# A change to a kernel

A Trainium2 kernel in raw Bass. Each change is traced through the code before it is run; then its result is given, and at the end why.

## The inputs

From the reference program:

~~~python
D_MODEL = 2048
BATCH = 1
SEQ = 256
DEPTH = 2
HEAD_DIM = 128
ATTN_HEADS = 12
ATTN_WIDTH = ATTN_HEADS * HEAD_DIM
DILATION_PATTERNS = ((128, 1), (512, 4), (2048, 16))
ATTN_BLOCK = 128
CONV_WIDTH = 1536
CONV_KERNEL = 3
RET_HEADS = 12
RET_HEAD_DIM = 128
RET_WIDTH = RET_HEADS * RET_HEAD_DIM
RET_CHUNK = 128
ROPE_BASE = 10000.0
NORM_EPS = 1e-6
IN_WIDTHS = (ATTN_WIDTH, ATTN_WIDTH, ATTN_WIDTH, ATTN_WIDTH,
             CONV_WIDTH, CONV_WIDTH, CONV_WIDTH, CONV_WIDTH,
             RET_WIDTH, RET_WIDTH, RET_WIDTH, RET_WIDTH,
             D_MODEL, D_MODEL, D_MODEL)
N_IN = sum(IN_WIDTHS)
kernel_name = "hybrid_dilated_conv_retention_gated_merge"
_drawn_inputs = setup_inputs
def setup_inputs(seed: int = 0) -> dict:
    key = jax.random.key(seed)
    ks = jax.random.split(key, 11)
    f32 = jnp.float32
    x = jax.random.normal(ks[0], (BATCH, SEQ, D_MODEL), f32)
    pre_norm_g = 1.0 + 0.1 * jax.random.normal(ks[1], (DEPTH, D_MODEL), f32)
    post_norm_g = 1.0 + 0.1 * jax.random.normal(ks[2], (DEPTH, D_MODEL), f32)
    w_in = jax.random.normal(ks[3], (DEPTH, D_MODEL, N_IN), f32) * (D_MODEL ** -0.5)
    conv_w = jax.random.normal(ks[4], (DEPTH, CONV_KERNEL, CONV_WIDTH), f32) * (CONV_KERNEL ** -0.5)
    conv_b = 0.02 * jax.random.normal(ks[5], (DEPTH, CONV_WIDTH), f32)
    w_branch_a = jax.random.normal(ks[6], (DEPTH, ATTN_WIDTH, D_MODEL), f32) * (ATTN_WIDTH ** -0.5)
    w_branch_c = jax.random.normal(ks[7], (DEPTH, CONV_WIDTH, D_MODEL), f32) * (CONV_WIDTH ** -0.5)
    w_branch_r = jax.random.normal(ks[8], (DEPTH, RET_WIDTH, D_MODEL), f32) * (RET_WIDTH ** -0.5)
    w_out = jax.random.normal(ks[9], (DEPTH, D_MODEL, D_MODEL), f32) * (D_MODEL ** -0.5)
    return {"x": x, "pre_norm_g": pre_norm_g, "post_norm_g": post_norm_g, "w_in": w_in,
            "conv_w": conv_w, "conv_b": conv_b, "w_branch_a": w_branch_a,
            "w_branch_c": w_branch_c, "w_branch_r": w_branch_r, "w_out": w_out}
def setup_inputs(seed=0):
    import zlib
    import numpy as np
    out = dict(_drawn_inputs(seed))
    spreads = {}
    factors = {'conv_b': 3.398}
    for name, (base, spread) in spreads.items():
        noise = np.random.default_rng([zlib.crc32(name.encode()), seed]).standard_normal(out[name].shape)
        drawn = base * np.exp(spread * noise) if base else spread * noise
        out[name] = __import__('jax').numpy.asarray(drawn.astype(out[name].dtype))
    for name, factor in factors.items():
        out[name] = (out[name] * factor).astype(out[name].dtype)
    return out
~~~

## The kernel

This version passes the check below. Parts that the changes do not touch are left out, as marked.

~~~python
import math
from contextlib import ExitStack
import numpy as np
import concourse.bass as bass
from concourse import mybir
F32 = mybir.dt.float32
F32R = mybir.dt.float32r
ALU = mybir.AluOpType
ACT = mybir.ActivationFunctionType
AX_X = mybir.AxisListType.X
P = 128
DEPTH = 2
D_MODEL = 2048
SEQ = 256
TILES = SEQ // P
WIDTH = 1536
HEADS = WIDTH // P
DILATIONS = ((128, 1), (512, 4), (2048, 16))
ROPE_BASE = 10000.0
EPS = 1e-6
COLS = 512
HPB = COLS // P
GROUPS = WIDTH // COLS
OUT_BLOCKS = D_MODEL // COLS
KT = D_MODEL // P
KT_MIX = WIDTH // P
CHUNK = 4
HALF = 2
RAW_SLOTS = 4
SPLIT_SLOTS = 4
SIDE_BANKS = 4
MIXERS = ("attention", "conv", "retention")
SECTION = {"attention": {"q": 0, "k": 1, "v": 2, "z": 3},
           "conv": {"u": 4, "b": 5, "c": 6, "z": 7},
           "retention": {"q": 8, "k": 9, "v": 10, "z": 11}}
ROLES = {"attention": "vqkz", "conv": "ucbz", "retention": "vqkz"}
GATES_AT = 12 * GROUPS
STEPS = {"attention": TILES + TILES + HPB + HPB + HPB // 2 + TILES,
         "conv": TILES + TILES,
         "retention": TILES + TILES + HPB + HPB // 2 + TILES}
X_STEPS = TILES * KT // HPB
MERGE_STEPS = TILES * OUT_BLOCKS
CONST_PARTS = (("ident", P), ("log_count", 3 * P), ("causal", 3 * P), ("cos", TILES * 64),
               ("sin", TILES * 64), ("neg_sin", TILES * 64), ("gamma_q", TILES * HEADS),
               ("gamma_v", TILES * HEADS))
CONST_AT, CONST_COLS = {}, 0
# ... lines 47 to 49 left out
PARAM_COLS = KT + 4 * KT_MIX
# ... lines 51 to 64 left out
BLOCKS = layer_blocks()
NBLOCKS = len(BLOCKS)
FIRST_HALF = [0]
for _b in BLOCKS:
    FIRST_HALF.append(FIRST_HALF[-1] + _b[2] // HALF)
HALVES = FIRST_HALF[-1]
CHUNKS = HALVES * HALF // CHUNK
BLOCK_OF = [n for n, _b in enumerate(BLOCKS) for _ in range(_b[2] // HALF)]
PER_BLOCK_GROUP = len(ROLES["attention"])
MIXER_BLOCKS = PER_BLOCK_GROUP * GROUPS + 2 * OUT_BLOCKS
AHEAD = SPLIT_SLOTS
def first_block(mixer, g):
    return MIXER_BLOCKS * MIXERS.index(mixer) + PER_BLOCK_GROUP * g
def step0(mixer, g):
    before = X_STEPS
    for m in MIXERS[:MIXERS.index(mixer)]:
        before += GROUPS * STEPS[m]
    return before + g * STEPS[mixer]
MERGE_STEP0 = step0("retention", GROUPS)
SIDE_STEPS = MERGE_STEP0 + MERGE_STEPS
assert NBLOCKS % 2 == 0 and SIDE_STEPS % SIDE_BANKS == 0
assert HALVES % SPLIT_SLOTS == 0 and CHUNKS % RAW_SLOTS == 0
B = KT // HALF
def due(table, offset=0):
    out = {}
    for mixer, whats in table.items():
        for g in range(GROUPS):
            for what, at in whats:
                out.setdefault(FIRST_HALF[first_block(mixer, g)] + at + offset, []).append((what, mixer, g))
    return out
PE_DUE = due({
# ... lines 96 to 100 left out
ACT_DUE = due({
# ... lines 102 to 105 left out
DVE_DUE = due({
# ... lines 107 to 111 left out
EVICT_DUE = {FIRST_HALF[n + 1] - 1 + AHEAD: n for n in range(NBLOCKS)}
MERGE_BLOCK0 = first_block("retention", GROUPS) + OUT_BLOCKS
MERGE_DUE = {FIRST_HALF[MERGE_BLOCK0 + j + 1] + 2: j for j in range(OUT_BLOCKS)}
MERGE_DRAIN_DUE = {h + AHEAD: j for h, j in MERGE_DUE.items()}
def build(nc, x, w_in, w_attention, w_conv, w_retention, w_out, post_g, params, consts, out):
# ... lines 117 to 123 left out
    x_rows = x.rearrange("(t p) d -> p t d", p=P)
    out_rows = out.rearrange("(t p) d -> p t d", p=P)
    with ExitStack() as ctx:
        def sb(name, shape, dt=F32):
            return ctx.enter_context(nc.sbuf_tensor(name, shape, dt))
        def sem(name):
            return ctx.enter_context(nc.semaphore(name))
# ... lines 131 to 133 left out
        hT_lead = sb("hT_lead", [P, KT, SEQ], F32R)
        hT_trail = sb("hT_trail", [P, KT, SEQ], F32R)
        oT_lead = sb("oT_lead", [P, KT_MIX, SEQ], F32R)
        oT_trail = sb("oT_trail", [P, KT_MIX, SEQ], F32R)
        merged = sb("merged", [P, TILES, D_MODEL])
        gates = sb("gates", [P, TILES, D_MODEL])
        post_gain = sb("post_gain", [P, D_MODEL])
        v_sb = sb("v_sb", [P, TILES, COLS])
        q_sb = sb("q_sb", [P, TILES, COLS])
        k_sb = sb("k_sb", [P, TILES, COLS])
        z_sb = sb("z_sb", [P, TILES, COLS])
# ... lines 145 to 149 left out
        par = sb("par", [P, PARAM_COLS])
        cst = sb("cst", [P, CONST_COLS])
        stat = sb("stat", [P, 64])
        exponent = sb("exponent", [P, 8])
        ps = [ctx.enter_context(nc.psum_tensor(f"ps{i}", [P, COLS], F32)) for i in range(8)]
        def const(name):
            a, b = CONST_AT[name]
            return cst[:, a:b]
        ident = const("ident")
        gamma_q = const("gamma_q").rearrange("p (h t) -> p h t", t=TILES)
        gamma_v = const("gamma_v").rearrange("p (h t) -> p h t", t=TILES)
        rope = {n: const(n).rearrange("p (t f) -> p t f", t=TILES) for n in ("cos", "sin", "neg_sin")}
        pre_gain = par[:, 0:KT]
        tap = [par[:, KT + i * KT_MIX:KT + (i + 1) * KT_MIX] for i in range(3)]
        conv_bias = par[:, KT + 3 * KT_MIX:KT + 4 * KT_MIX]
        x_ssq, x_rstd = stat[:, 0:2], stat[:, 2:4]
        y_ssq, y_sum, y_rstd = stat[:, 4:12], stat[:, 12:14], stat[:, 14:16]
# ... lines 167 to 169 left out
        work2 = work[:, 0:2 * COLS].rearrange("p (s c) -> p s c", s=2)
# ... lines 171 to 174 left out
        half_done = sem("half_done")
        evicted = [sem(f"evicted{i}") for i in range(2)]
        side_ready = sem("side_ready")
        drained = [sem(f"drained{i}") for i in range(SIDE_BANKS)]
        loads_in = sem("loads_in")
        zeroed = sem("zeroed")
        params_in = sem("params_in")
        x_new = sem("x_new")
        x_squared = sem("x_squared")
        x_mean = sem("x_mean")
        x_rstd_ready = sem("x_rstd_ready")
        xn_ready = sem("xn_ready")
        x_lead = sem("x_lead")
        x_trail = sem("x_trail")
        sig_ready = sem("sig_ready")
# ... lines 190 to 209 left out
        residual_out = sem("residual_out")
        sp_passed = sem("sp_passed")
        pool_passed = sem("pool_passed")
        def chunk_landed(l, i):
            return raw_in[i % RAW_SLOTS], l * (16 * CHUNKS // RAW_SLOTS) + 16 * (i // RAW_SLOTS + 1)
        def done_half(l, h):
            return half_done, l * HALVES + (SPLIT_SLOTS + h + 1)
        def done_block(l, n):
            return done_half(l, FIRST_HALF[n + 1] - 1)
        def moved_out(l, n):
            return evicted[n % 2], l * (TILES * NBLOCKS // 2) + TILES * (n // 2 + 2)
        def bank_free(l, n):
            return evicted[n % 2], l * (TILES * NBLOCKS // 2) + TILES * (n // 2 + 1)
        def step_ready(l, m):
            return side_ready, l * SIDE_STEPS + (m + 1)
        def step_drained(l, m):
            return drained[m % SIDE_BANKS], l * (SIDE_STEPS // SIDE_BANKS) + (m // SIDE_BANKS + 2)
        def side_bank_free(l, m):
            return drained[m % SIDE_BANKS], l * (SIDE_STEPS // SIDE_BANKS) + (m // SIDE_BANKS + 1)
        def count(semaphore, per_layer):
            return lambda l, n: (semaphore, l * per_layer + n)
# ... lines 231 to 235 left out
        def lead_no(mixer, g, t):
            return TILES * group_no[mixer, g] + t + 1
        def merge_lead_no(j, t):
            return TILES * 3 * GROUPS + TILES * j + t + 1
        def bank(n, t):
            return ps[2 * (n % 2) + t]
        def side(m):
            return ps[4 + m % SIDE_BANKS]
        def tok(t):
            return slice(t * P, (t + 1) * P)
        def head(h):
            return slice(h * P, (h + 1) * P)
        def heads4(ap):
            return ap.rearrange("p (h c) -> p h c", h=HPB)
        block = ctx.enter_context(nc.Block())
        @block.sync
        def _(sp):
            sp.dma_start(gates[:, :, :], x_rows).then_inc(loads_in, 16)
            sp.dma_start(cst[:, :], consts).then_inc(loads_in, 16)
            with sp.Fori(0, DEPTH) as l:
                for n, (name, col, tiles, _what) in enumerate(BLOCKS):
                    for c in range(tiles // CHUNK):
                        i = FIRST_HALF[n] * HALF // CHUNK + c
                        sp.wait_ge(trail_ready, l * HALVES + (2 * i + 2))
                        sp.sem_inc(sp_passed, 1)
                        sp.dma_start(
                            raw[:, i % RAW_SLOTS, :].rearrange("p (k n) -> p k n", k=CHUNK),
                            weights[name][:, bass.ds(l * tiles + c * CHUNK, CHUNK), col:col + COLS],
                        ).then_inc(raw_in[i % RAW_SLOTS], 16)
        @block.gpsimd
        def _(pool):
            def wait(semaphore, value):
                pool.wait_ge(semaphore, value)
                pool.sem_inc(pool_passed, 1)
            def rstd(src, mean_sem, mean_value, dst, width, n):
                pool.tensor_scalar(dst, src, 1.0 / width, EPS, ALU.mult, ALU.add).then_inc(mean_sem, 1)
                pool.wait_ge(mean_sem, mean_value)
                return pool.tensor_tensor(dst, dst, exponent[:, 0:n], ALU.pow)
            pool.memset(exponent[:, :], -0.5).then_inc(zeroed, 1)
            pool.memset(prodT[:, :, 0:2], 0.0).then_inc(zeroed, 1)
            pool.wait_ge(zeroed, 2)
            pool.dma_start(out, x).then_inc(residual_out, 16)
            with pool.Fori(0, DEPTH) as l:
                wait(x_new, l * TILES + TILES)
                pool.dma_start(par[:, :], params[:, bass.ds(l * PARAM_COLS, PARAM_COLS)]).then_inc(params_in, 16)
                pool.dma_start(post_gain[:, :], post_g[bass.ds(l, 1), :].to_broadcast((P, D_MODEL))).then_inc(params_in, 16)
                wait(x_squared, l * TILES + TILES)
                rstd(x_ssq, x_mean, l + 1, x_rstd, D_MODEL, 2).then_inc(x_rstd_ready, 1)
                for g in range(GROUPS):
                    wait(o_ssq_ready, l * GROUPS + (g + 1))
                    rstd(o_ssq, o_mean, l * GROUPS + (g + 1), o_rstd, P, 8).then_inc(o_rstd_ready, 1)
                wait(*merged_tiles(l, 2 * TILES * OUT_BLOCKS))
                wait(residual_out, l * 16 + 16)
                pool.dma_start(gates[:, :, :], out_rows).then_inc(residual_in, 16)
                wait(y_sum_ready, l + 1)
                rstd(y_sum, y_mean, l + 1, y_rstd, D_MODEL, 2).then_inc(y_rstd_ready, 1)
                wait(x_new, l * TILES + 2 * TILES)
                pool.dma_start(out_rows, gates[:, :, :]).then_inc(residual_out, 16)
            pool.wait_ge(residual_out, 16 * (DEPTH + 1))
        @block.tensor
        def _(pe):
            def transposes(l, m, sources):
                pe.wait_ge(*side_bank_free(l, m))
                for i, s in enumerate(sources):
                    last = pe.transpose(side(m)[:, head(i)], s, ident)
                last.then_inc(side_ready, 1)
# ... lines 302 to 366 left out
            def wait_stationary(l, n, k):
                kind, mixer, _role, j = BLOCKS[n][3]
                if n == 0 and k == 0:
                    pe.wait_ge(x_trail, l * X_STEPS + X_STEPS)
                elif kind == "branch" and j == 0 and k == 0:
                    if mixer == "conv":
                        pe.wait_ge(conv_trail, l * (TILES * GROUPS) + TILES * GROUPS)
                    else:
                        s = step0(mixer, GROUPS - 1) + STEPS[mixer] - TILES
                        for t in range(TILES):
                            pe.wait_ge(*step_drained(l, s + t))
                elif kind == "out" and j == 0 and k % HPB == 0:
                    for t in range(TILES):
                        pe.wait_ge(*step_drained(l, MERGE_STEP0 + TILES * (k // HPB) + t))
            def multiply(l, h):
                n = BLOCK_OF[h]
                kind = BLOCKS[n][3][0]
                lead, trail = (oT_lead, oT_trail) if kind == "branch" else (hT_lead, hT_trail)
                slot = h % SPLIT_SLOTS
                k0 = HALF * (h - FIRST_HALF[n])
                wait_stationary(l, n, k0)
                if k0 == 0:
                    pe.wait_ge(*bank_free(l, n))
                pe.wait_ge(trail_ready, l * HALVES + (2 * RAW_SLOTS + h + 1))
                for i in range(HALF):
                    k = k0 + i
                    wl = w_lead[:, slot, i * COLS:(i + 1) * COLS]
                    wt = w_trail[:, slot, i * COLS:(i + 1) * COLS]
                    for t in range(TILES):
                        acc = bank(n, t)[:, :]
                        pe.matmul(acc, lead[:, k, tok(t)], wl, start=(k == 0), stop=False)
                        pe.matmul(acc, lead[:, k, tok(t)], wt, start=False, stop=False)
                        last = pe.matmul(acc, trail[:, k, tok(t)], wl, start=False,
                                         stop=(k == BLOCKS[n][2] - 1))
                last.then_inc(half_done, 1)
            pe.wait_ge(loads_in, 32)
            with pe.Fori(0, DEPTH) as l:
                for m in range(X_STEPS):
                    t, c = divmod(m, KT // HPB)
                    pe.wait_ge(xn_ready, l * TILES + (t + 1))
                    transposes(l, m, [merged[:, t, head(HPB * c + i)] for i in range(HPB)])
                for h in range(HALVES):
                    multiply(l, h)
                    for what, mixer, g in PE_DUE.get(h, []):
                        side_steps(l, what, mixer, g)
                    if h in MERGE_DUE:
                        j = MERGE_DUE[h]
                        pe.wait_ge(*merged_tiles(l, TILES * (OUT_BLOCKS + j + 1)))
                        for t in range(TILES):
                            transposes(l, MERGE_STEP0 + TILES * j + t,
                                       [merged[:, t, head(HPB * j + i)] for i in range(HPB)])
        @block.scalar
        def _(act):
            def split_lead(l, h):
                i = h * HALF // CHUNK
                part = (h * HALF % CHUNK) * COLS
                if part == 0:
                    act.wait_ge(*chunk_landed(l, i))
                act.wait_ge(half_done, l * HALVES + (h + 1))
                act.activation(w_lead[:, h % SPLIT_SLOTS, :], raw[:, i % RAW_SLOTS, part:part + HALF * COLS],
                               ACT.Copy).then_inc(lead_ready, 1)
            def evict(l, n):
                kind, mixer, role, j = BLOCKS[n][3]
                if kind == "mix":
                    copy_to = {("attention", "v"): v_sb, ("attention", "q"): q_sb, ("attention", "k"): k_sb,
                               ("conv", "u"): v_sb, ("conv", "b"): k_sb}.get((mixer, role))
                    if copy_to is not None:
                        act.wait_ge(*done_block(l, n))
                        for t in range(TILES):
                            act.activation(copy_to[:, t, :], bank(n, t)[:, :], ACT.Copy).then_inc(evicted[n % 2], 1)
                    elif role == "z":
                        act.wait_ge(*done_block(l, n))
                        for t in range(TILES):
                            act.activation(z_sb[:, t, :], bank(n, t)[:, :], ACT.Sigmoid).then_inc(sig_ready, 1)
                elif kind == "gate":
                    act.wait_ge(*done_block(l, n))
                    if mixer == MIXERS[0] and j == 0:
                        act.wait_ge(residual_out, l * 16 + 16)
                    for t in range(TILES):
                        act.activation(gates[:, t, COLS * j:COLS * (j + 1)], bank(n, t)[:, :],
                                       ACT.Sigmoid).then_inc(evicted[n % 2], 1)
                elif kind == "out":
                    act.wait_ge(*done_block(l, n))
                    for t in range(TILES):
                        act.activation(z_sb[:, t, :], bank(n, t)[:, :], ACT.Square,
                                       accum_out=y_ssq[:, OUT_BLOCKS * t + j:OUT_BLOCKS * t + j + 1]).then_inc(y_squared, 1)
            def lead_of_step(l, s, dst):
                act.wait_ge(*step_ready(l, s))
                act.activation(dst, heads4(side(s)[:, :]), ACT.Copy).then_inc(out_lead, 1)
            def side_work(l, what, mixer, g):
# ... lines 457 to 483 left out
                elif what == "out":
                    s0 = m + STEPS[mixer] - TILES
                    for t in range(TILES):
                        dst = oT_lead[:, HPB * g:HPB * (g + 1), tok(t)]
                        if mixer == "conv":
                            act.wait_ge(*step_drained(l, s0 + t))
                            act.activation(dst, heads4(work2[:, t, :]), ACT.Copy).then_inc(out_lead, 1)
                        else:
                            lead_of_step(l, s0 + t, dst)
            act.wait_ge(loads_in, 32)
            with act.Fori(0, DEPTH) as l:
                for t in range(TILES):
                    act.wait_ge(x_new, l * TILES + TILES)
                    act.activation(merged[:, t, :], gates[:, t, :], ACT.Square,
                                   accum_out=x_ssq[:, t:t + 1]).then_inc(x_squared, 1)
                for m in range(X_STEPS):
                    t, c = divmod(m, KT // HPB)
                    act.wait_ge(*step_drained(l, m))
                    act.activation(hT_lead[:, HPB * c:HPB * (c + 1), tok(t)], heads4(work2[:, m % 2, :]),
                                   ACT.Copy).then_inc(x_lead, 1)
                for h in range(HALVES + AHEAD):
                    if h < HALVES:
                        split_lead(l, h)
                    if h in EVICT_DUE:
# ... lines 508 to 515 left out
        def _(dve):
            def split_trail(l, h):
                i = h * HALF // CHUNK
                part = (h * HALF % CHUNK) * COLS
                s = h % SPLIT_SLOTS
                dve.wait_ge(lead_ready, l * HALVES + (h + 1))
                dve.tensor_tensor(w_trail[:, s, :], raw[:, i % RAW_SLOTS, part:part + HALF * COLS],
                                  w_lead[:, s, :].bitcast(F32), ALU.subtract).then_inc(trail_ready, 1)
            def rotate(l, n, g, role):
                dst = q_sb if role == "q" else k_sb
                dve.wait_ge(*done_block(l, n))
                for t in range(TILES):
                    src = bank(n, t)[:, :].rearrange("p (h s f) -> p h s f", h=HPB, s=2)
                    cos_part = work2[:, 0, :].rearrange("p (h s f) -> p h s f", h=HPB, s=2)
                    sin_part = work2[:, 1, :].rearrange("p (h s f) -> p h s f", h=HPB, s=2)
                    if t > 0:
                        dve.wait_ge(*rotated_tiles(l, TILES * (2 * g + "qk".index(role)) + t))
                    for s in range(2):
                        table = rope["neg_sin" if s == 0 else "sin"][:, t, :]
                        dve.tensor_tensor(sin_part[:, :, s, :], src[:, :, 1 - s, :],
                                          table.unsqueeze(1).to_broadcast((P, HPB, 64)), ALU.mult)
                    cos = rope["cos"][:, t, :].unsqueeze(1).unsqueeze(1).to_broadcast((P, HPB, 2, 64))
                    dve.tensor_tensor(cos_part, src, cos, ALU.mult).then_inc(evicted[n % 2], 1)
                    dve.wait_ge(evicted[n % 2], l * (TILES * NBLOCKS // 2) + (TILES * (n // 2 + 1) + t + 1))
                    dve.tensor_tensor(dst[:, t, :], work2[:, 0, :], work2[:, 1, :], ALU.add).then_inc(rotated, 1)
            def evict(l, n):
                kind, mixer, role, j = BLOCKS[n][3]
                if kind == "mix" and role == "z":
                    for t in range(TILES):
                        dve.wait_ge(*sig_tiles(l, TILES * group_no[mixer, j] + t + 1))
                        dve.tensor_tensor(z_sb[:, t, :], bank(n, t)[:, :], z_sb[:, t, :],
                                          ALU.mult).then_inc(evicted[n % 2], 1)
                elif kind == "mix" and mixer == "retention" and role in "qk":
                    rotate(l, n, j, role)
                elif kind == "mix" and mixer == "retention":
                    dve.wait_ge(*done_block(l, n))
                    for t in range(TILES):
                        gv = gamma_v[:, HPB * j:HPB * (j + 1), t].unsqueeze(2).to_broadcast((P, HPB, P))
                        dve.tensor_tensor(heads4(v_sb[:, t, :]), heads4(bank(n, t)[:, :]), gv,
                                          ALU.mult).then_inc(evicted[n % 2], 1)
                elif kind == "mix" and role == "c":
                    dve.wait_ge(*moved_out(l, n - 1))
                    dve.wait_ge(*done_block(l, n))
                    for t in range(TILES):
                        dve.tensor_tensor(q_sb[:, t, :], bank(n, t)[:, :], v_sb[:, t, :],
                                          ALU.mult).then_inc(evicted[n % 2], 1)
                elif kind == "branch":
                    b = MIXERS.index(mixer)
                    cols = slice(COLS * j, COLS * (j + 1))
                    dve.wait_ge(*moved_out(l, n - OUT_BLOCKS))
                    dve.wait_ge(*done_block(l, n))
                    for t in range(TILES):
                        dst = merged if b == 0 else gates
                        dve.tensor_tensor(dst[:, t, cols], bank(n, t)[:, :], gates[:, t, cols],
                                          ALU.mult).then_inc(evicted[n % 2], 1)
                    if b > 0:
                        dve.wait_ge(*moved_out(l, n))
                        for t in range(TILES):
                            dve.tensor_tensor(merged[:, t, cols], merged[:, t, cols], gates[:, t, cols],
                                              ALU.add).then_inc(merged_ready, 1)
                elif kind == "out":
                    if j == 0:
                        dve.wait_ge(*step_ready(l, MERGE_STEP0 + MERGE_STEPS - 1))
                        dve.wait_ge(params_in, l * 32 + 32)
                    for t in range(TILES):
                        dve.wait_ge(y_squared, l * (TILES * OUT_BLOCKS) + (TILES * j + t + 1))
                        dve.tensor_tensor(merged[:, t, COLS * j:COLS * (j + 1)], bank(n, t)[:, :],
                                          post_gain[:, COLS * j:COLS * (j + 1)], ALU.mult).then_inc(evicted[n % 2], 1)
            def trail_of_step(l, s, lead_count, lead, dst):
                dve.wait_ge(*lead_steps(l, lead_count))
                dve.tensor_tensor(dst, heads4(side(s)[:, :]), lead.bitcast(F32),
                                  ALU.subtract).then_inc(drained[s % SIDE_BANKS], 1)
            def side_work(l, what, mixer, g):
# ... lines 589 to 654 left out
                elif what in ("conv0", "conv1", "conv2"):
                    i = int(what[-1])
                    if i == 0:
                        for t in range(TILES):
                            dve.wait_ge(*step_drained(l, m + t))
                        dve.wait_ge(params_in, l * 32 + 32)
                    for c in range(HPB):
# ... lines 662 to 671 left out
                elif what == "out":
# ... lines 673 to 681 left out
                    for t in range(TILES):
                        lead = oT_lead[:, HPB * g:HPB * (g + 1), tok(t)]
                        dst = oT_trail[:, HPB * g:HPB * (g + 1), tok(t)]
                        if mixer == "conv":
                            dve.wait_ge(*lead_steps(l, lead_no(mixer, g, t)))
                            dve.tensor_tensor(dst, heads4(work2[:, t, :]), lead.bitcast(F32),
                                              ALU.subtract).then_inc(conv_trail, 1)
                        else:
                            trail_of_step(l, s0 + t, lead_no(mixer, g, t), lead, dst)
            def x_trail_of(l, m):
                t, c = divmod(m, KT // HPB)
                dve.wait_ge(x_lead, l * X_STEPS + (m + 1))
                dve.tensor_tensor(hT_trail[:, HPB * c:HPB * (c + 1), tok(t)], heads4(work2[:, m % 2, :]),
                                  hT_lead[:, HPB * c:HPB * (c + 1), tok(t)].bitcast(F32),
                                  ALU.subtract).then_inc(x_trail, 1)
# ... lines 697 to 702 left out
            dve.wait_ge(loads_in, 32)
            dve.wait_ge(zeroed, 2)
            dve.sem_inc(x_new, TILES)
            with dve.Fori(0, DEPTH) as l:
                dve.wait_ge(x_rstd_ready, l + 1)
                for t in range(TILES):
                    dve.tensor_scalar(merged[:, t, :], gates[:, t, :], x_rstd[:, t:t + 1], None,
                                      ALU.mult).then_inc(xn_ready, 1)
                dve.wait_ge(params_in, l * 32 + 32)
                for m in range(X_STEPS):
                    t, c = divmod(m, KT // HPB)
                    if m >= 2:
                        dve.wait_ge(x_trail, l * X_STEPS + (m - 1))
                    dve.wait_ge(*step_ready(l, m))
                    gain = pre_gain[:, HPB * c:HPB * (c + 1)].unsqueeze(2).to_broadcast((P, HPB, P))
                    dve.tensor_tensor(heads4(work2[:, m % 2, :]), heads4(side(m)[:, :]), gain,
                                      ALU.mult).then_inc(drained[m % SIDE_BANKS], 1)
                    if m >= 1:
                        x_trail_of(l, m - 1)
                x_trail_of(l, X_STEPS - 1)
                for h in range(HALVES + AHEAD):
                    if h < HALVES:
                        split_trail(l, h)
                    if h in EVICT_DUE:
# ... lines 727 to 735 left out
                dve.tensor_reduce(y_sum, y_ssq.rearrange("p (t j) -> p t j", t=TILES), AX_X,
                                  ALU.add).then_inc(y_sum_ready, 1)
                dve.wait_ge(residual_in, l * 16 + 16)
                dve.wait_ge(y_rstd_ready, l + 1)
                for t in range(TILES):
                    dve.scalar_tensor_tensor(gates[:, t, :], merged[:, t, :], y_rstd[:, t:t + 1],
                                             gates[:, t, :], ALU.mult, ALU.add).then_inc(x_new, 1)
def constants():
    tq, tk = np.arange(SEQ)[:, None], np.arange(SEQ)[None, :]
    held = np.zeros((SEQ, SEQ))
    for window, dil in DILATIONS:
        held += (tq >= tk) & ((tq - tk) % dil == 0) & (tq - tk <= window)
    log_count = np.where(held > 0, np.log(np.maximum(held, 1.0)), -1e30)
    causal = (tk >= tq).astype(np.float64)
    parts = {
        "ident": np.eye(P),
        "log_count": np.concatenate([log_count[:P, :P], log_count[P:, :]], 1),
        "causal": np.concatenate([causal[:P, :], causal[P:, P:]], 1),
    }
    half = P // 2
    freq = (np.float32(ROPE_BASE) ** (-np.arange(half, dtype=np.float32) / np.float32(half))).astype(np.float32)
    angle = (np.arange(SEQ, dtype=np.float32)[:, None] * freq[None, :]).astype(np.float64)
    by_tile = lambda a: a.reshape(TILES, P, -1).transpose(1, 0, 2).reshape(P, -1)
    parts["cos"], parts["sin"] = by_tile(np.cos(angle)), by_tile(np.sin(angle))
    parts["neg_sin"] = -parts["sin"]
    log_gamma = np.log1p(-np.exp2(-5.0 - np.arange(HEADS)))
    decay = np.arange(SEQ).reshape(TILES, P).T[:, None, :] * log_gamma[None, :, None]
    parts["gamma_q"] = np.exp(decay).reshape(P, -1)
    parts["gamma_v"] = (np.exp(-decay) * P ** -0.5).reshape(P, -1)
    return np.concatenate([parts[n] for n, _ in CONST_PARTS], 1).astype(np.float32)
def kernel(x, pre_norm_g, post_norm_g, w_in, conv_w, conv_b, w_branch_a, w_branch_c, w_branch_r, w_out):
    import concourse.bacc as bacc
    from concourse.bass_utils import run_bass_kernel_spmd
    def by_channel(a):
        a = np.asarray(a)
        return a.reshape(DEPTH, -1, P).transpose(2, 0, 1)
    params = np.concatenate([by_channel(pre_norm_g), by_channel(conv_w), by_channel(conv_b)], 2)
# ... lines 773 to 781 left out
    aps = [nc.dram_tensor(k, v.shape, mybir.dt.from_np(v.dtype), kind="ExternalInput").ap()
           for k, v in arrays.items()]
    out = nc.dram_tensor("out", (SEQ, D_MODEL), F32, kind="ExternalOutput").ap()
# ... lines 785 to 788 left out
~~~

## The check

Each version is built for the chip and then run in the instruction-level simulator with its race detector on. The run must end, and the outputs must be finite and agree with the reference within bounds. A version can fail by a data race, a semaphore race, a deadlock, NaN or inf, wrong values, a read of memory that it has not written, or a refusal by the build. The simulator fills memory that was never written with NaN and refuses most reads of bytes that still belong to an earlier tile.

## Change 1, to the kernel above

~~~diff
--- before.py
+++ after.py
@@ -73,6 +73,7 @@
 PER_BLOCK_GROUP = len(ROLES["attention"])
 MIXER_BLOCKS = PER_BLOCK_GROUP * GROUPS + 2 * OUT_BLOCKS
 AHEAD = SPLIT_SLOTS
+X_AHEAD = 4
 def first_block(mixer, g):
     return MIXER_BLOCKS * MIXERS.index(mixer) + PER_BLOCK_GROUP * g
 def step0(mixer, g):
@@ -147,9 +148,10 @@
         prodT = sb("prodT", [P, HPB, 2 + SEQ])
         probs = sb("probs", [P, HPB, 3 * P])
         probsT = sb("probsT", [P, HPB, 3 * P])
+        par_all = sb("par_all", [P, DEPTH * PARAM_COLS])
         par = sb("par", [P, PARAM_COLS])
         cst = sb("cst", [P, CONST_COLS])
-        stat = sb("stat", [P, 64])
+        stat = sb("stat", [P, 72])
         exponent = sb("exponent", [P, 8])
         ps = [ctx.enter_context(nc.psum_tensor(f"ps{i}", [P, COLS], F32)) for i in range(8)]
         def const(name):
@@ -162,7 +164,7 @@
         pre_gain = par[:, 0:KT]
         tap = [par[:, KT + i * KT_MIX:KT + (i + 1) * KT_MIX] for i in range(3)]
         conv_bias = par[:, KT + 3 * KT_MIX:KT + 4 * KT_MIX]
-        x_ssq, x_rstd = stat[:, 0:2], stat[:, 2:4]
+        x_ssq, x_sum, x_rstd = stat[:, 56:64], stat[:, 0:2], stat[:, 2:4]
         y_ssq, y_sum, y_rstd = stat[:, 4:12], stat[:, 12:14], stat[:, 14:16]
         neg_max, row_sum, row_inv = stat[:, 16:24], stat[:, 24:32], stat[:, 32:40]
         o_ssq, o_rstd = stat[:, 40:48], stat[:, 48:56]
@@ -176,16 +178,18 @@
         evicted = [sem(f"evicted{i}") for i in range(2)]
         side_ready = sem("side_ready")
         drained = [sem(f"drained{i}") for i in range(SIDE_BANKS)]
-        loads_in = sem("loads_in")
+        ident_in = sem("ident_in")
+        tables_in = sem("tables_in")
+        x_in = [sem(f"x_in{j}") for j in range(OUT_BLOCKS)]
         zeroed = sem("zeroed")
-        params_in = sem("params_in")
+        par_ready = sem("par_ready")
+        post_gain_in = sem("post_gain_in")
         x_new = sem("x_new")
         x_squared = sem("x_squared")
+        x_sum_ready = sem("x_sum_ready")
         x_mean = sem("x_mean")
         x_rstd_ready = sem("x_rstd_ready")
-        xn_ready = sem("xn_ready")
         x_lead = sem("x_lead")
-        x_trail = sem("x_trail")
         sig_ready = sem("sig_ready")
         rotated = sem("rotated")
         maxes = sem("maxes")
@@ -250,8 +254,8 @@
         block = ctx.enter_context(nc.Block())
         @block.sync
         def _(sp):
-            sp.dma_start(gates[:, :, :], x_rows).then_inc(loads_in, 16)
-            sp.dma_start(cst[:, :], consts).then_inc(loads_in, 16)
+            sp.dma_start(ident, consts[:, 0:P]).then_inc(ident_in, 16)
+            sp.dma_start(gates[:, :, 0:COLS], x_rows[:, :, 0:COLS]).then_inc(x_in[0], 16)
             with sp.Fori(0, DEPTH) as l:
                 for n, (name, col, tiles, _what) in enumerate(BLOCKS):
                     for c in range(tiles // CHUNK):
@@ -271,27 +275,30 @@
                 pool.tensor_scalar(dst, src, 1.0 / width, EPS, ALU.mult, ALU.add).then_inc(mean_sem, 1)
                 pool.wait_ge(mean_sem, mean_value)
                 return pool.tensor_tensor(dst, dst, exponent[:, 0:n], ALU.pow)
+            pool.dma_start(par_all[:, :], params).then_inc(tables_in, 16)
+            pool.dma_start(cst[:, P:], consts[:, P:]).then_inc(tables_in, 16)
             pool.memset(exponent[:, :], -0.5).then_inc(zeroed, 1)
             pool.memset(prodT[:, :, 0:2], 0.0).then_inc(zeroed, 1)
             pool.wait_ge(zeroed, 2)
+            pool.wait_ge(half_done, SPLIT_SLOTS + 2 * B)
             pool.dma_start(out, x).then_inc(residual_out, 16)
             with pool.Fori(0, DEPTH) as l:
-                wait(x_new, l * TILES + TILES)
-                pool.dma_start(par[:, :], params[:, bass.ds(l * PARAM_COLS, PARAM_COLS)]).then_inc(params_in, 16)
-                pool.dma_start(post_gain[:, :], post_g[bass.ds(l, 1), :].to_broadcast((P, D_MODEL))).then_inc(params_in, 16)
-                wait(x_squared, l * TILES + TILES)
-                rstd(x_ssq, x_mean, l + 1, x_rstd, D_MODEL, 2).then_inc(x_rstd_ready, 1)
+                wait(x_sum_ready, l + 1)
+                rstd(x_sum, x_mean, l + 1, x_rstd, D_MODEL, 2).then_inc(x_rstd_ready, 1)
+                pool.dma_start(post_gain[:, :], post_g[bass.ds(l, 1), :].to_broadcast((P, D_MODEL))).then_inc(post_gain_in, 16)
                 for g in range(GROUPS):
                     wait(o_ssq_ready, l * GROUPS + (g + 1))
                     rstd(o_ssq, o_mean, l * GROUPS + (g + 1), o_rstd, P, 8).then_inc(o_rstd_ready, 1)
                 wait(*merged_tiles(l, 2 * TILES * OUT_BLOCKS))
-                wait(residual_out, l * 16 + 16)
+                wait(residual_out, l * (16 * OUT_BLOCKS) + 16)
                 pool.dma_start(gates[:, :, :], out_rows).then_inc(residual_in, 16)
                 wait(y_sum_ready, l + 1)
                 rstd(y_sum, y_mean, l + 1, y_rstd, D_MODEL, 2).then_inc(y_rstd_ready, 1)
-                wait(x_new, l * TILES + 2 * TILES)
-                pool.dma_start(out_rows, gates[:, :, :]).then_inc(residual_out, 16)
-            pool.wait_ge(residual_out, 16 * (DEPTH + 1))
+                for j in range(OUT_BLOCKS):
+                    cols = slice(COLS * j, COLS * (j + 1))
+                    wait(x_new, l * X_STEPS + (X_STEPS + TILES * (j + 1)))
+                    pool.dma_start(out_rows[:, :, cols], gates[:, :, cols]).then_inc(residual_out, 16)
+            pool.wait_ge(residual_out, 16 * (DEPTH * OUT_BLOCKS + 1))
         @block.tensor
         def _(pe):
             def transposes(l, m, sources):
@@ -366,8 +373,9 @@
                         transposes(l, s0 + t, [z_sb[:, t, head(h)] for h in range(HPB)])
             def wait_stationary(l, n, k):
                 kind, mixer, _role, j = BLOCKS[n][3]
-                if n == 0 and k == 0:
-                    pe.wait_ge(x_trail, l * X_STEPS + X_STEPS)
+                if n == 0 and k % HPB == 0:
+                    for t in range(TILES):
+                        pe.wait_ge(*step_drained(l, TILES * (k // HPB) + t))
                 elif kind == "branch" and j == 0 and k == 0:
                     if mixer == "conv":
                         pe.wait_ge(conv_trail, l * (TILES * GROUPS) + TILES * GROUPS)
@@ -399,14 +407,18 @@
                         last = pe.matmul(acc, trail[:, k, tok(t)], wl, start=False,
                                          stop=(k == BLOCKS[n][2] - 1))
                 last.then_inc(half_done, 1)
-            pe.wait_ge(loads_in, 32)
+            def x_steps(l, first, last):
+                for m in range(first, last):
+                    j, t = divmod(m, TILES)
+                    pe.wait_ge(x_new, l * X_STEPS + (m + 1))
+                    transposes(l, m, [gates[:, t, head(HPB * j + i)] for i in range(HPB)])
+            pe.wait_ge(ident_in, 16)
             with pe.Fori(0, DEPTH) as l:
-                for m in range(X_STEPS):
-                    t, c = divmod(m, KT // HPB)
-                    pe.wait_ge(xn_ready, l * TILES + (t + 1))
-                    transposes(l, m, [merged[:, t, head(HPB * c + i)] for i in range(HPB)])
+                x_steps(l, 0, SIDE_BANKS)
                 for h in range(HALVES):
                     multiply(l, h)
+                    if h % 2 == 1 and SIDE_BANKS + h < X_STEPS:
+                        x_steps(l, SIDE_BANKS + h - 1, SIDE_BANKS + h + 1)
                     for what, mixer, g in PE_DUE.get(h, []):
                         side_steps(l, what, mixer, g)
                     if h in MERGE_DUE:
@@ -427,24 +439,28 @@
                                ACT.Copy).then_inc(lead_ready, 1)
             def evict(l, n):
                 kind, mixer, role, j = BLOCKS[n][3]
+                if n == 0:
+                    act.wait_ge(x_rstd_ready, l + 1)
                 if kind == "mix":
                     copy_to = {("attention", "v"): v_sb, ("attention", "q"): q_sb, ("attention", "k"): k_sb,
                                ("conv", "u"): v_sb, ("conv", "b"): k_sb}.get((mixer, role))
                     if copy_to is not None:
                         act.wait_ge(*done_block(l, n))
                         for t in range(TILES):
-                            act.activation(copy_to[:, t, :], bank(n, t)[:, :], ACT.Copy).then_inc(evicted[n % 2], 1)
+                            act.activation(copy_to[:, t, :], bank(n, t)[:, :], ACT.Copy,
+                                           scale=x_rstd[:, t:t + 1]).then_inc(evicted[n % 2], 1)
                     elif role == "z":
                         act.wait_ge(*done_block(l, n))
                         for t in range(TILES):
-                            act.activation(z_sb[:, t, :], bank(n, t)[:, :], ACT.Sigmoid).then_inc(sig_ready, 1)
+                            act.activation(z_sb[:, t, :], bank(n, t)[:, :], ACT.Sigmoid,
+                                           scale=x_rstd[:, t:t + 1]).then_inc(sig_ready, 1)
                 elif kind == "gate":
                     act.wait_ge(*done_block(l, n))
                     if mixer == MIXERS[0] and j == 0:
-                        act.wait_ge(residual_out, l * 16 + 16)
+                        act.wait_ge(residual_out, l * (16 * OUT_BLOCKS) + 16)
                     for t in range(TILES):
                         act.activation(gates[:, t, COLS * j:COLS * (j + 1)], bank(n, t)[:, :],
-                                       ACT.Sigmoid).then_inc(evicted[n % 2], 1)
+                                       ACT.Sigmoid, scale=x_rstd[:, t:t + 1]).then_inc(evicted[n % 2], 1)
                 elif kind == "out":
                     act.wait_ge(*done_block(l, n))
                     for t in range(TILES):
@@ -490,20 +506,36 @@
                             act.activation(dst, heads4(work2[:, t, :]), ACT.Copy).then_inc(out_lead, 1)
                         else:
                             lead_of_step(l, s0 + t, dst)
-            act.wait_ge(loads_in, 32)
+            def x_lead_of(l, m):
+                j, t = divmod(m, TILES)
+                act.wait_ge(*step_ready(l, m))
+                for i in range(HPB):
+                    k = HPB * j + i
+                    last = act.activation(hT_lead[:, k, tok(t)], side(m)[:, head(i)], ACT.Copy,
+                                          scale=pre_gain[:, k:k + 1])
+                last.then_inc(x_lead, 1)
+            for j in range(1, OUT_BLOCKS):
+                cols = slice(COLS * j, COLS * (j + 1))
+                act.dma_start(gates[:, :, cols], x_rows[:, :, cols]).then_inc(x_in[j], 16)
             with act.Fori(0, DEPTH) as l:
-                for t in range(TILES):
-                    act.wait_ge(x_new, l * TILES + TILES)
-                    act.activation(merged[:, t, :], gates[:, t, :], ACT.Square,
-                                   accum_out=x_ssq[:, t:t + 1]).then_inc(x_squared, 1)
-                for m in range(X_STEPS):
-                    t, c = divmod(m, KT // HPB)
-                    act.wait_ge(*step_drained(l, m))
-                    act.activation(hT_lead[:, HPB * c:HPB * (c + 1), tok(t)], heads4(work2[:, m % 2, :]),
-                                   ACT.Copy).then_inc(x_lead, 1)
-                for h in range(HALVES + AHEAD):
+                split_lead(l, 0)
+                act.wait_ge(par_ready, l + 1)
+                for j in range(OUT_BLOCKS):
+                    for t in range(TILES):
+                        x_lead_of(l, TILES * j + t)
+                    if j + 1 < X_AHEAD:
+                        split_lead(l, j + 1)
+                for h in range(X_AHEAD, HALVES + AHEAD):
                     if h < HALVES:
                         split_lead(l, h)
+                    if h - X_AHEAD < OUT_BLOCKS:
+                        j = h - X_AHEAD
+                        cols = slice(COLS * j, COLS * (j + 1))
+                        for t in range(TILES):
+                            act.wait_ge(x_new, l * X_STEPS + X_STEPS)
+                            c = OUT_BLOCKS * t + j
+                            act.activation(merged[:, t, cols], gates[:, t, cols], ACT.Square,
+                                           accum_out=x_ssq[:, c:c + 1]).then_inc(x_squared, 1)
                     if h in EVICT_DUE:
                         evict(l, EVICT_DUE[h])
                     for what, mixer, g in ACT_DUE.get(h, []):
@@ -526,39 +558,44 @@
                 dve.wait_ge(*done_block(l, n))
                 for t in range(TILES):
                     src = bank(n, t)[:, :].rearrange("p (h s f) -> p h s f", h=HPB, s=2)
-                    cos_part = work2[:, 0, :].rearrange("p (h s f) -> p h s f", h=HPB, s=2)
                     sin_part = work2[:, 1, :].rearrange("p (h s f) -> p h s f", h=HPB, s=2)
                     if t > 0:
                         dve.wait_ge(*rotated_tiles(l, TILES * (2 * g + "qk".index(role)) + t))
                     for s in range(2):
                         table = rope["neg_sin" if s == 0 else "sin"][:, t, :]
-                        dve.tensor_tensor(sin_part[:, :, s, :], src[:, :, 1 - s, :],
-                                          table.unsqueeze(1).to_broadcast((P, HPB, 64)), ALU.mult)
-                    cos = rope["cos"][:, t, :].unsqueeze(1).unsqueeze(1).to_broadcast((P, HPB, 2, 64))
-                    dve.tensor_tensor(cos_part, src, cos, ALU.mult).then_inc(evicted[n % 2], 1)
+                        dve.scalar_tensor_tensor(sin_part[:, :, s, :], src[:, :, 1 - s, :], x_rstd[:, t:t + 1],
+                                                 table.unsqueeze(1).to_broadcast((P, HPB, 64)),
+                                                 ALU.mult, ALU.mult)
+                    cos = rope["cos"][:, t, :].unsqueeze(1).to_broadcast((P, 2 * HPB, 64))
+                    dve.scalar_tensor_tensor(
+                        work2[:, 0, :].rearrange("p (h f) -> p h f", f=64),
+                        bank(n, t)[:, :].rearrange("p (h f) -> p h f", f=64), x_rstd[:, t:t + 1], cos,
+                        ALU.mult, ALU.mult).then_inc(evicted[n % 2], 1)
                     dve.wait_ge(evicted[n % 2], l * (TILES * NBLOCKS // 2) + (TILES * (n // 2 + 1) + t + 1))
                     dve.tensor_tensor(dst[:, t, :], work2[:, 0, :], work2[:, 1, :], ALU.add).then_inc(rotated, 1)
             def evict(l, n):
                 kind, mixer, role, j = BLOCKS[n][3]
+                if n == 0:
+                    dve.wait_ge(x_rstd_ready, l + 1)
                 if kind == "mix" and role == "z":
                     for t in range(TILES):
                         dve.wait_ge(*sig_tiles(l, TILES * group_no[mixer, j] + t + 1))
-                        dve.tensor_tensor(z_sb[:, t, :], bank(n, t)[:, :], z_sb[:, t, :],
-                                          ALU.mult).then_inc(evicted[n % 2], 1)
+                        dve.scalar_tensor_tensor(z_sb[:, t, :], bank(n, t)[:, :], x_rstd[:, t:t + 1],
+                                                 z_sb[:, t, :], ALU.mult, ALU.mult).then_inc(evicted[n % 2], 1)
                 elif kind == "mix" and mixer == "retention" and role in "qk":
                     rotate(l, n, j, role)
                 elif kind == "mix" and mixer == "retention":
                     dve.wait_ge(*done_block(l, n))
                     for t in range(TILES):
                         gv = gamma_v[:, HPB * j:HPB * (j + 1), t].unsqueeze(2).to_broadcast((P, HPB, P))
-                        dve.tensor_tensor(heads4(v_sb[:, t, :]), heads4(bank(n, t)[:, :]), gv,
-                                          ALU.mult).then_inc(evicted[n % 2], 1)
+                        dve.scalar_tensor_tensor(heads4(v_sb[:, t, :]), heads4(bank(n, t)[:, :]),
+                                                 x_rstd[:, t:t + 1], gv, ALU.mult, ALU.mult).then_inc(evicted[n % 2], 1)
                 elif kind == "mix" and role == "c":
                     dve.wait_ge(*moved_out(l, n - 1))
                     dve.wait_ge(*done_block(l, n))
                     for t in range(TILES):
-                        dve.tensor_tensor(q_sb[:, t, :], bank(n, t)[:, :], v_sb[:, t, :],
-                                          ALU.mult).then_inc(evicted[n % 2], 1)
+                        dve.scalar_tensor_tensor(q_sb[:, t, :], bank(n, t)[:, :], x_rstd[:, t:t + 1],
+                                                 v_sb[:, t, :], ALU.mult, ALU.mult).then_inc(evicted[n % 2], 1)
                 elif kind == "branch":
                     b = MIXERS.index(mixer)
                     cols = slice(COLS * j, COLS * (j + 1))
@@ -576,7 +613,7 @@
                 elif kind == "out":
                     if j == 0:
                         dve.wait_ge(*step_ready(l, MERGE_STEP0 + MERGE_STEPS - 1))
-                        dve.wait_ge(params_in, l * 32 + 32)
+                        dve.wait_ge(post_gain_in, l * 16 + 16)
                     for t in range(TILES):
                         dve.wait_ge(y_squared, l * (TILES * OUT_BLOCKS) + (TILES * j + t + 1))
                         dve.tensor_tensor(merged[:, t, COLS * j:COLS * (j + 1)], bank(n, t)[:, :],
@@ -657,7 +694,6 @@
                     if i == 0:
                         for t in range(TILES):
                             dve.wait_ge(*step_drained(l, m + t))
-                        dve.wait_ge(params_in, l * 32 + 32)
                     for c in range(HPB):
                         ch = HPB * g + c
                         src = prodT[:, c, 2 - i:2 - i + SEQ]
@@ -689,40 +725,41 @@
                         else:
                             trail_of_step(l, s0 + t, lead_no(mixer, g, t), lead, dst)
             def x_trail_of(l, m):
-                t, c = divmod(m, KT // HPB)
+                j, t = divmod(m, TILES)
                 dve.wait_ge(x_lead, l * X_STEPS + (m + 1))
-                dve.tensor_tensor(hT_trail[:, HPB * c:HPB * (c + 1), tok(t)], heads4(work2[:, m % 2, :]),
-                                  hT_lead[:, HPB * c:HPB * (c + 1), tok(t)].bitcast(F32),
-                                  ALU.subtract).then_inc(x_trail, 1)
+                for i in range(HPB):
+                    k = HPB * j + i
+                    last = dve.scalar_tensor_tensor(hT_trail[:, k, tok(t)], side(m)[:, head(i)],
+                                                    pre_gain[:, k:k + 1], hT_lead[:, k, tok(t)].bitcast(F32),
+                                                    ALU.mult, ALU.subtract)
+                last.then_inc(drained[m % SIDE_BANKS], 1)
             dve.sem_inc(trail_ready, 2 * RAW_SLOTS)
             dve.sem_inc(half_done, SPLIT_SLOTS)
             for e in evicted:
                 dve.sem_inc(e, TILES)
             for d in drained:
                 dve.sem_inc(d, 1)
-            dve.wait_ge(loads_in, 32)
+            for j in range(OUT_BLOCKS):
+                dve.wait_ge(x_in[j], 16)
+                dve.sem_inc(x_new, TILES)
+            dve.wait_ge(tables_in, 32)
             dve.wait_ge(zeroed, 2)
-            dve.sem_inc(x_new, TILES)
             with dve.Fori(0, DEPTH) as l:
-                dve.wait_ge(x_rstd_ready, l + 1)
-                for t in range(TILES):
-                    dve.tensor_scalar(merged[:, t, :], gates[:, t, :], x_rstd[:, t:t + 1], None,
-                                      ALU.mult).then_inc(xn_ready, 1)
-                dve.wait_ge(params_in, l * 32 + 32)
-                for m in range(X_STEPS):
-                    t, c = divmod(m, KT // HPB)
-                    if m >= 2:
-                        dve.wait_ge(x_trail, l * X_STEPS + (m - 1))
-                    dve.wait_ge(*step_ready(l, m))
-                    gain = pre_gain[:, HPB * c:HPB * (c + 1)].unsqueeze(2).to_broadcast((P, HPB, P))
-                    dve.tensor_tensor(heads4(work2[:, m % 2, :]), heads4(side(m)[:, :]), gain,
-                                      ALU.mult).then_inc(drained[m % SIDE_BANKS], 1)
-                    if m >= 1:
-                        x_trail_of(l, m - 1)
-                x_trail_of(l, X_STEPS - 1)
-                for h in range(HALVES + AHEAD):
+                dve.tensor_copy(par[:, :], par_all[:, bass.ds(l * PARAM_COLS, PARAM_COLS)]).then_inc(par_ready, 1)
+                split_trail(l, 0)
+                dve.wait_ge(par_ready, l + 1)
+                for j in range(OUT_BLOCKS):
+                    for t in range(TILES):
+                        x_trail_of(l, TILES * j + t)
+                    if j + 1 < X_AHEAD:
+                        split_trail(l, j + 1)
+                for h in range(X_AHEAD, HALVES + AHEAD):
                     if h < HALVES:
                         split_trail(l, h)
+                    if h == X_AHEAD + OUT_BLOCKS:
+                        dve.wait_ge(x_squared, l * X_STEPS + X_STEPS)
+                        dve.tensor_reduce(x_sum, x_ssq.rearrange("p (t j) -> p t j", t=TILES), AX_X,
+                                          ALU.add).then_inc(x_sum_ready, 1)
                     if h in EVICT_DUE:
                         evict(l, EVICT_DUE[h])
                     for what, mixer, g in DVE_DUE.get(h, []):
@@ -737,9 +774,11 @@
                                   ALU.add).then_inc(y_sum_ready, 1)
                 dve.wait_ge(residual_in, l * 16 + 16)
                 dve.wait_ge(y_rstd_ready, l + 1)
-                for t in range(TILES):
-                    dve.scalar_tensor_tensor(gates[:, t, :], merged[:, t, :], y_rstd[:, t:t + 1],
-                                             gates[:, t, :], ALU.mult, ALU.add).then_inc(x_new, 1)
+                for j in range(OUT_BLOCKS):
+                    cols = slice(COLS * j, COLS * (j + 1))
+                    for t in range(TILES):
+                        dve.scalar_tensor_tensor(gates[:, t, cols], merged[:, t, cols], y_rstd[:, t:t + 1],
+                                                 gates[:, t, cols], ALU.mult, ALU.add).then_inc(x_new, 1)
 def constants():
     tq, tk = np.arange(SEQ)[:, None], np.arange(SEQ)[None, :]
     held = np.zeros((SEQ, SEQ))
~~~

### Trace

1. Hunks in order.
- New constant `X_AHEAD = 4`.
- SBUF: `par_all` [P, 128] is added, and `stat` grows to 72 columns. `x_ssq` moves to 56:64, `x_sum` takes 0:2.
- Semaphores: `loads_in`, `params_in`, `xn_ready`, `x_trail` go; `ident_in`, `tables_in`, `x_in[4]`, `par_ready`, `post_gain_in`, `x_sum_ready` come.
- SP: loads `ident` and the first quarter of `gates`.
- Pool: loads `par_all` and `cst[:, P:]`, gains `wait_ge(half_done, SPLIT_SLOTS + 2 * B)`, takes `x_sum`, loads `post_gain` later, stores in four column parts.
- PE: transposes raw `gates`; four steps first, four between halves; `wait_stationary` waits on `drained`.
- ACT: `x_lead_of`, squares at h = 4 to 7, `scale=x_rstd`, and a wait on `x_rstd_ready` in `evict` for n = 0.
- DVE: the same wait, x_rstd folded into evictions, `x_trail_of` from PSUM, `x_sum` reduced at h = 8, `x_new` counted per quarter.

2. New SBUF storage. `PARAM_COLS` = 16 + 48 = 64, so `par_all` is 128 floats, 512 bytes, and `stat` adds 32 bytes. The growth is small, and raw, work and the split buffers are declared in omitted lines, so no total is formed. `stat[:, 56:64]` does not meet `o_rstd` at 48:56.

3. First loads. Is anything read before its DMA lands? PE waits `ident_in` at 16 before its transposes. DVE waits each `x_in[j]` at 16 and then does `sem_inc(x_new, TILES)`, so `x_new` reads 2, 4, 6, 8. PE step m reads `gates` quarter m // 2 after `x_new >= m + 1`: m = 0 and m = 1 need quarter 0, m = 7 needs 8. Each semaphore `x_in[j]` carries one DMA, so 16 means all of it landed. `par_all` and `cst` share `tables_in`, waited at the full 32 by DVE before its copy. Closed by that wait.

4. `par`. DVE copies it and increments `par_ready`; ACT waits `par_ready, l + 1` before `scale=pre_gain[...]`, DVE waits the same before `x_trail_of`. The ScalarE page allows a [128,1] pointer scale, and the PSUM input is a legal read. In `x_trail_of` only `side(m)` is a PSUM tensor input; the lead is SBUF. Legal.

5. Do the interleaved x steps in layer 0 make progress? PE issues steps 0 to 3 once each `drained` is at 1. Multiply h = 0 and 1 (k 0 to 3) need steps 0 and 1 drained, threshold 2. DVE runs `split_trail(0)`, x trails 0 and 1, `split_trail(1)`, so both halves can go. After h = 1, 4 + 1 < 8 and PE issues steps 4, 5, whose banks need `drained[0]` and `drained[1]` at 2: already met.
 ACT meanwhile does leads 2, 3, `split_lead(2)`, leads 4, 5, `split_lead(3)`, then leads 6, 7. Steps 6 and 7 come after multiply h = 3, which needs trail 3; DVE gives it after x trails 4 and 5. Half h = 2 (k0 = 4) waits steps 2, 3; h = 4 waits 4, 5; h = 6 waits 6, 7, threshold 3 on `drained[2]`, `drained[3]`. Each is incremented by `last.then_inc(drained[m % SIDE_BANKS], 1)`. No cycle here.

6. Squares and the mean. ACT at h = 4, 5, 6, 7 writes columns `OUT_BLOCKS * t + j`, all eight, with `x_squared` reaching 8. DVE at h = 4 + 4 = 8 waits for 8, reduces into `x_sum` and brings `x_sum_ready` to 1. That part is ordered, and `merged` is not otherwise in use at that point.

7. Who computes `x_rstd`? Only Pool, inside its loop: `wait(x_sum_ready, l + 1)` then `rstd(x_sum, ...)` with `.then_inc(x_rstd_ready, 1)`. Before the loop Pool now has `pool.wait_ge(half_done, SPLIT_SLOTS + 2 * B)`. With `B = KT // HALF` = 8 this is 4 + 16 = 20. `half_done` starts at 4 from `dve.sem_inc(half_done, SPLIT_SLOTS)` and gains one per multiplied half. So Pool needs sixteen halves, h = 0 to 15, finished.

8. Can PE finish half 15 before `x_rstd` exists? `layer_blocks` is left out, but block 0 multiplies all of hT: D_MODEL is 2048, sixteen k tiles, and `wait_stationary` for n = 0 counts them in fours. Then `FIRST_HALF[1]` = 8, and `EVICT_DUE` puts block 0 at 8 - 1 + 4 = 11.
 ACT at h = 11 runs `split_lead(l, 11)`: `half_done >= 12`, met once halves 0 to 7 are done. Next comes `evict(l, 0)`, whose first line is `act.wait_ge(x_rstd_ready, l + 1)`. ACT stops there, having issued leads 0 to 11 only. DVE likewise issues trail 11 and stops at its own `dve.wait_ge(x_rstd_ready, l + 1)`.

9. How far does PE go? `pe.wait_ge(trail_ready, l * HALVES + (2 * RAW_SLOTS + h + 1))` for h = 12 needs 21. DVE started it at 8 and has added 12, so it stands at 20. PE completes halves 0 to 11 and stops at h = 12. For h = 8 `bank_free(0, 1)` needs `evicted[1] >= 2`, the initial value, so halves 8 to 11 do run. Then `half_done` = 4 + 12 = 16.
 Pool wants 20. The ring is closed: Pool waits for PE, PE for DVE trail 12, DVE and ACT for `x_rstd_ready`, and that for Pool.

10. Might another increment of `half_done` free it? The printed ones are the DVE preload and the `last.then_inc(half_done, 1)` of `multiply`. `side_steps` is partly left out; `done_half` fixes the count at one per half plus four, so an extra increment there would break every block wait. Could Pool's wait be passed over? It sits ahead of the loop in Pool's own stream, so nothing later on Pool runs without it. A stall at 16 is below 20 in every schedule.

11. Remaining places. `post_gain` is reloaded once `x_sum_ready` for that layer is up, which DVE issues after the previous layer's output blocks and waits `x_squared` for; ordered. `residual_out` counts 16 + 64 per layer: 16, then 80 for l = 1, and finally 16 * 9 = 144, consistent. `x_new` per layer is 8, with the store waits at 8 + 2 * (j + 1), consistent. The rotate change keeps a single PSUM input and an SBUF table.

12. Weighing. Nothing met before h = 11 reads unwritten bytes or lacks an order in the printed lines. The certain fault is the wait for two blocks of halves placed before the only producer of `x_rstd`, while block 0's eviction at h = 11 holds back halves 12 to 15. The forecast is a hang in layer 0, with `half_done` at 16 against 20.

Verdict before the run: it deadlocks (chance of passing: 3 in 100).

### Result

The version deadlocked.

~~~text
DeadlockException: Deadlock detected!
simulate(): machine quiescent with 29 timeline(s) still parked — deadlock:
  core 0 I-10665: parked on SemWait { wait: SyncWait { sync_type: semaphore, id: 127, ant_name: Some("x_rstd_ready"), wait_mode: sem_ge_reg, wait_value: None, wait_reg: Some("Activation_tmp_10532") }, receive_overhead_ns: 4 }
  core 0 I-13519: parked on SemWait { wait: SyncWait { sync_type: semaphore, id: 127, ant_name: Some("x_rstd_ready"), wait_mode: sem_ge_reg, wait_value: None, wait_reg: Some("DVE_tmp_13410") }, receive_overhead_ns: 11 }
  core 0 I-162: parked on SemWait { wait: SyncWait { sync_type: semaphore, id: 105, ant_name: Some("trail_ready"), wait_mode: sem_ge_reg, wait_value: None, wait_reg: Some("SP_tmp_159") }, receive_overhead_ns: 0 }
  core 0 I-2185: parked on SemWait { wait: SyncWait { sync_type: semaphore, id: 106, ant_name: Some("half_done"), wait_mode: sem_ge_imm, wait_value: Some(20), wait_reg: None }, receive_overhead_ns: 8 }
  core 0 I-2550: parked on SemWait { wait: SyncWait { sync_type: semaphore, id: 105, ant_name: Some("trail_ready"), wait_mode: sem_ge_reg, wait_value: None, wait_reg: Some("PE_tmp_2547") }, receive_overhead_ns: 29 }
[cut]
~~~

## Trying a fix

Steps 7 to 9 found it: I-2185 is Pool's wait for `half_done` at 20, which stops at 16, and both evictions park on `x_rstd_ready`. The repair must let Pool pass before half 12; `SPLIT_SLOTS + B`, 12, still delays the copy past block 0. The message is cut.

~~~diff
--- before.py
+++ after.py
@@ -281,5 +281,5 @@
             pool.memset(prodT[:, :, 0:2], 0.0).then_inc(zeroed, 1)
             pool.wait_ge(zeroed, 2)
-            pool.wait_ge(half_done, SPLIT_SLOTS + 2 * B)
+            pool.wait_ge(half_done, SPLIT_SLOTS + B)
             pool.dma_start(out, x).then_inc(residual_out, 16)
             with pool.Fori(0, DEPTH) as l:
~~~

Halves 0 to 7 bring `half_done` to 12 without `x_rstd`, and the splits and squares they need come before h = 11 on ACT and DVE. Pool then finds `x_sum_ready`, and both evictions proceed. The increments of `half_done` are ordered on PE behind the preload. What remains is a second fault hidden in layer 1 or in left-out lines, such as another reader of a moved semaphore; the printed counts agree. Chance of passing: 88 in 100.

The patched version passed the check.

The run confirms that Pool passes and that both layers finish with agreeing outputs; it was not run on a chip. The patch cures the fault: the wait stays, with a count that PE reaches without `x_rstd`. It gives up eight halves of the delay on `pool.dma_start(out, x)`. That 12 falls just past block 0 rests on the left-out `layer_blocks`. No other printed line needs the same mending.

## Why change 1 failed

The deciding rule comes from the code: a wait may not stand ahead, on the same engine, of the increment that its own condition needs. Before the change Pool had no wait on `half_done`, and x was scaled by `x_rstd` before its transposes, so block 0's eviction did not wait for it. A chip would hang too; the Trainium skill's "Debugging Trainium Hangs" page lists unsatisfiable semaphore waits as a cause. Not run there.

The trace in hindsight. The forecast was right, and by the true cause. Steps 7 to 9 decided it, and their numbers hold.

Step 8 took block 0's eight halves by inference, since `layer_blocks` is left out. Step 10 inferred from the block waits that the left-out part of `side_steps` adds nothing to `half_done`. The message and the runs agree with both. The pass of the patched version, with only this threshold changed, supports the closings of steps 3 to 6 and 11 in the simulator.

To carry over. When a wait is added ahead of an engine's loop to delay a DMA, check how far the awaited counter can climb without anything that engine produces later. Where a result such as `x_rstd` moves from the start of the layer to the first eviction, recount the last half that can be multiplied before that eviction, and keep the threshold at or below the count that the semaphore holds after that half, its preload included: here 4 + 12 = 16.
